# A change to a kernel

A Trainium2 kernel in raw Bass. Each change is traced through the code before it is run; then its result is given, and at the end why.

## The inputs

From the reference program:

~~~python
D_MODEL = 2048
BATCH = 1
SEQ = 512
DEPTH = 1
MEM_LEN = 256
EPS = 1e-6
HG_HEADS = 6
HG_DK = 128
HG_DV = 128
HG_WIDTH = HG_HEADS * HG_DK
HG_CHUNK = 64
DIL_GROUPS = ((128, 1), (512, 4), (2048, 16))
DIL_HEADS_PER_GROUP = 4
DIL_HEADS = DIL_HEADS_PER_GROUP * len(DIL_GROUPS)
DIL_HEAD_DIM = 64
DIL_WIDTH = DIL_HEADS * DIL_HEAD_DIM
DIL_QBLOCK = 128
ALIBI_MAX = 8.0
MEM_HEADS = 4
MEM_HEAD_DIM = 128
MEM_WIDTH = MEM_HEADS * MEM_HEAD_DIM
N_BRANCH = 3
MIX_WIDTH = HG_WIDTH + DIL_WIDTH + MEM_WIDTH
N_IN = 5 * HG_WIDTH + 3 * DIL_WIDTH + MEM_WIDTH + N_BRANCH * D_MODEL
PEER_HEADS = 8
PEER_NKEYS = 128
PEER_N_EXPERTS = PEER_NKEYS * PEER_NKEYS
PEER_HALF = 128
PEER_QDIM = 2 * PEER_HALF
PEER_TOPK = 16
PEER_TBLOCK = 64
kernel_name = "hybrid_hgrn2_dilated_mem_peer_encoder"
_drawn_inputs = setup_inputs
def setup_inputs(seed: int = 0) -> dict:
    key = jax.random.key(seed)
    ks = jax.random.split(key, 20)
    f32 = jnp.float32
    def nrm(k, shape, scale):
        return jax.random.normal(k, shape, f32) * scale
    D = D_MODEL
    return {
        "x": nrm(ks[0], (BATCH, SEQ, D), 1.0),
        "mem": nrm(ks[1], (BATCH, MEM_LEN, D), 1.0),
        "g_mix": 1.0 + nrm(ks[2], (DEPTH, D), 0.02),
        "w_in": nrm(ks[3], (DEPTH, D, N_IN), D ** -0.5),
        "b_gate": nrm(ks[4], (DEPTH, N_BRANCH * D), 0.02),
        "lb_fwd_logits": nrm(ks[5], (DEPTH + 1, HG_WIDTH), 0.1),
        "lb_bwd_logits": nrm(ks[6], (DEPTH + 1, HG_WIDTH), 0.1),
        "g_hgrn": 1.0 + nrm(ks[7], (DEPTH, HG_DV), 0.02),
        "w_mem_kv": nrm(ks[8], (DEPTH, D, 2 * MEM_WIDTH), D ** -0.5),
        "g_mem": 1.0 + nrm(ks[9], (DEPTH, D), 0.02),
        "w_up": nrm(ks[10], (DEPTH, MIX_WIDTH, D), MIX_WIDTH ** -0.5),
        "w_out": nrm(ks[11], (DEPTH, D, D), D ** -0.5),
        "g_ffn": 1.0 + nrm(ks[12], (DEPTH, D), 0.02),
        "w_peer_q": nrm(ks[13], (DEPTH, D, PEER_HEADS * PEER_QDIM), D ** -0.5),
        "peer_sub_keys": nrm(ks[14], (DEPTH, 2, PEER_NKEYS, PEER_HALF), PEER_HALF ** -0.5),
        "peer_u": nrm(ks[15], (DEPTH, PEER_N_EXPERTS, D), D ** -0.5),
        "peer_v": nrm(ks[16], (DEPTH, PEER_N_EXPERTS, D), 0.5),
        "g_final": 1.0 + nrm(ks[17], (D,), 0.02),
    }
def setup_inputs(seed=0):
    import zlib
    import numpy as np
    out = dict(_drawn_inputs(seed))
    spreads = {}
    factors = {'b_gate': 5.08, 'g_hgrn': 14.327, 'g_mem': 7.655, 'g_final': 7.988, 'g_ffn': 3.147}
    for name, (base, spread) in spreads.items():
        noise = np.random.default_rng([zlib.crc32(name.encode()), seed]).standard_normal(out[name].shape)
        drawn = base * np.exp(spread * noise) if base else spread * noise
        out[name] = __import__('jax').numpy.asarray(drawn.astype(out[name].dtype))
    for name, factor in factors.items():
        out[name] = (out[name] * factor).astype(out[name].dtype)
    return out
~~~

## The kernel

This version passes the check below. Parts that the changes do not touch are left out, as marked.

~~~python
from contextlib import ExitStack
import concourse.bass as bass
from concourse import mybir
ALU = mybir.AluOpType
ACT = mybir.ActivationFunctionType
F32 = mybir.dt.float32
F32R = mybir.dt.float32r
U32 = mybir.dt.uint32
I32 = mybir.dt.int32
AX_X = mybir.AxisListType.X
P = 128
D = 2048
KT = D // P
T = 512
TT = T // P
MEM = 256
# ... lines 17 to 21 left out
MH = 4
# ... lines 23 to 26 left out
HT = 8
# ... lines 28 to 30 left out
N_KV = 2 * MH
N_MQ = MH
# ... lines 33 to 40 left out
C_MQ = N_KV
# ... lines 42 to 45 left out
C_OUT = C_UP + KT
C_PQ = C_OUT + KT
# ... lines 48 to 75 left out
C_ID, C_ONE, C_DM = 0, P, 2 * P
C_SCAN = C_DM + 3 * DMW
C_IOTA = C_SCAN + TT * (P + 1)
C_IO16 = C_IOTA + P
C_SL = C_IO16 + TOPK
NCONST = C_SL + 12
P_MIX, P_MEM, P_FFN, P_FIN = 0, KT, 2 * KT, 3 * KT
# ... lines 83 to 86 left out
NPRM = P_HG + 1
class Steps:
    def __init__(self, sem, names, base=0):
        self.sem, self.names, self.n = sem, list(names), len(names)
        self.where = {s: k + 1 for k, s in enumerate(self.names)}
        self.base, self.next = base, 0
        assert len(self.where) == self.n
    def done(self, instruction, name):
        assert self.names[self.next % self.n] == name, (self.names[self.next % self.n], name)
        self.next += 1
        instruction.then_inc(self.sem, 1)
    def at(self, name, it=0):
        return it * self.n + (self.base + self.where[name])
    def wait(self, eng, name, it=0):
        eng.wait_ge(self.sem, self.at(name, it))
    def wait_iterations(self, eng, it):
        eng.wait_ge(self.sem, it * self.n + self.base)
def norm_names(r):
# ... lines 105 to 111 stand in the diff
    return act, dve + xn + (lo if r == 1 else [])
def mem_names():
    u = [(h, tt) for h in range(MH) for tt in range(TT)]
    pe = [f"vt{h}" for h in range(MH)] + [f"sc{h}{tt}" for h, tt in u[:2]]
    for k, (h, tt) in enumerate(u):
# ... lines 117 to 123 left out
    for k, (h, tt) in enumerate(u):
# ... lines 125 to 141 left out
    first = len(FIRST_DVE_LOWS)
# ... lines 143 to 159 left out
TRIPLES = [(tt, a) for tt in range(TT) for a in range(2)]
# ... lines 161 to 202 left out
def encoder_block_kernel(nc, x_t, mem_t, const, level_mask, params, sub_keys_t,
                         w_kv, w_in, w_up, w_out, w_pq, w_u, w_v, out_t):
    ctx = ExitStack()
    with ctx:
        def sb(name, shape, dt=F32):
            return ctx.enter_context(nc.sbuf_tensor(name, shape, dt))
        def sem(name):
            return ctx.enter_context(nc.semaphore(name))
# ... lines 211 to 223 left out
        xhi, xlo = x_split[:, 0], x_split[:, 1]
# ... lines 225 to 228 left out
        cst = sb("constants", [P, NCONST])
        lmask = sb("level_masks", [P, 7, P], I32)
        prm = sb("parameters", [P, NPRM])
# ... lines 232 to 234 left out
        arena = sb("arena", [P, WA])
        arena_at = nc.sbuf_base - 4 * WA
        ident = cst[:, C_ID:C_ID + P]
        ones = cst[:, C_ONE:C_ONE + P]
        dist = cst[:, C_DM:C_DM + 3 * DMW].rearrange("p (g w) -> p g w", g=3)
        scan_ones = cst[:, C_SCAN:C_SCAN + TT * (P + 1)]
        iota = cst[:, C_IOTA:C_IOTA + P]
        iota16 = cst[:, C_IO16:C_IO16 + TOPK]
# ... lines 243 to 245 left out
        acc = bank[0:2]
        w_loaded = [sem(f"w_loaded{s}") for s in range(4)]
        w_hi_made = sem("w_hi_made")
# ... lines 249 to 255 stand in the diff
        lb_dve = sem("lower_bound_dve")
        lb_act = sem("lower_bound_act")
        pads_zero = sem("pads_zero")
# ... lines 259 to 315 left out
        squared = [sem(f"squared{r}") for r in range(4)]
        summed = [sem(f"squares_summed{r}") for r in range(4)]
        norm_constants = sem("norm_constants")
# ... lines 319 to 325 stand in the diff
        UP = ["bg", "m1", "m2", "m3", "a1", "a2"]
        up = Steps(sem("merge_dve"), UP, 2 * len(UP))
        tk = Steps(sem("topk_dve"), topk_names(), 1)
# ... lines 329 to 335 left out
            return bank[4] if g == 0 else bank[7][:, P * (g - 1):P * g]
        def mix_tile(k):
            return early(k) if k < HT else hres if k == KT - 1 else late[:, k - HT]
# ... lines 339 to 347 stand in the diff
            n = 1
            for k in shape:
                n *= k
            assert at + n <= WA, (at, shape)
            v = arena[:, at:at + n]
            names = "abcd"[:len(shape)]
            if len(shape) > 1:
                v = v.rearrange(f"p ({' '.join(names)}) -> p {' '.join(names)}",
                                **{k: s for k, s in zip(names[:-1], shape[:-1])})
            return v
        class Area:
            def __init__(self, at=0):
                self.at = at
            def __call__(self, *shape):
                v = carve(self.at, *shape)
# ... lines 363 to 365 left out
                self.at += n
                return v
        a = Area()
# ... lines 369 to 375 stand in the diff
        a = Area()
        qm = a(MH, T)
        vm = a(MT, MH, P)
        pm = a(2, MEM)
        ptm = a(2, MT, P)
        om = a(2, T)
        m_end = a.at
        kvm = carve(KT * T, N_KV, MEM)
        a = Area()
        pd = a(2, 3, T)
        ptd = a(2, TT + 2, P)
        od = a(3, T)
        vp = a(3, 2, TT, P)
        assert a.at <= WA - 11 * T
        gst = carve(WA - 2 * T, 2, T)
        qkv = carve(WA - 2 * T - 9 * T, 3, 3, T)
# ... lines 392 to 481 left out
        rms = [small[:, 24 + TT * r:24 + TT * r + TT] for r in range(4)]
# ... lines 483 to 509 left out
        def _(sp):
# ... lines 511 to 557 left out
            def stream_values(w, first):
# ... lines 559 to 563 left out
                def residual(part):
                    two = slice(2 * part, 2 * part + 2)
                    sp.dma_start(yv[:, two], res_dram[two].rearrange("k p t -> p k t")).then_inc(residual_in[part], 16)
# ... lines 567 to 588 left out
                for n in range(4, KT):
                    low_made(0, n - 4)
                    sp.dma_start(raw[n % 4][:], w[n]).then_inc(w_loaded[n % 4], 16)
                    for part in {4: (0,), 5: (1,), 6: (2, 3), 7: (4,), 8: (5,), 9: (6,), 10: (7,)}.get(n, ()):
                        residual(part)
                with sp.Fori(1, w.shape[0] // KT) as s:
# ... lines 595 to 613 left out
            with sp.Fori(2, PAIRS) as i:
# ... lines 615 to 617 left out
        def _(pool):
            def low_halves(first, end):
                with pool.Fori(first // 4, end // 4) as i:
                    for s in range(4):
                        pool.wait_ge(w_hi_made, 4 * i + (s + 1))
                        nc.gpsimd.tensor_tensor(wlo[s][:], raw[s][:], whi[s][:], ALU.subtract).then_inc(w_lo_made, 1)
            def odd_tiles(r, src, his, lows):
# ... lines 625 to 634 stand in the diff
            def add_gate(tt, e):
                if tt == 0 and e == 0:
                    pool.wait_ge(sparse_index, N_INDEX)
# ... lines 638 to 646 left out
            for k, v in enumerate((extra_numbers[last_tokens, 0], extra_numbers[last_tokens, 1])):
# ... lines 648 to 652 left out
            low_halves(2 * C_V, 2 * C_V + 4)
# ... lines 654 to 668 left out
            def gather_row(n):
# ... lines 670 to 675 left out
                index = extra_index[:, n:n + 1] if e < 0 else v_index[:, e:e + 1]
                nc.gpsimd.indirect_dma_start(rows[:, n % ROW_BUFS], None, v_rows, bass.IndirectOffsetOnAxis(index, 0))\
                    .then_inc(rows_in[n % ROW_BUFS], 16)
            for q in range(2 * NK):
                m = 2 * C_V + 4 + q
                if m < HALVES and not low_by_dve((q + 4) // KT, (q + 4) % KT):
                    pool.wait_ge(w_hi_made, m + 1)
                    nc.gpsimd.tensor_tensor(wlo[m % 4][:], raw[m % 4][:], whi[m % 4][:], ALU.subtract)\
# ... lines 684 to 687 left out
        def _(act):
            A = nc.scalar
            def round_half(q, s, first=False):
                act.wait_ge(w_loaded[s], 16 * q + 16)
                if not first:
                    act.wait_ge(half_done, 4 * q + (s - 3))
                A.activation(whi[s][:], raw[s][:], ACT.Copy).then_inc(w_hi_made, 1)
            def ahead(n, i, per, part):
                m = 2 * n + 4 + part
# ... lines 697 to 710 stand in the diff
                act.sem_inc(s_, 16)
            for s_ in (gates_made, score_saved):
                act.sem_inc(s_, 1)
            act.sem_inc(pair_gelu, 3)
            def square_tile(r, src, k, width):
                n = square_slots(r)
                if k >= n and not (r < 2 and k == KT - 1):
# ... lines 718 to 725 stand in the diff
            def sqrt_table():
                A.activation(small[:, 77:78], ones[:, 0:1], ACT.Sqrt)
# ... lines 728 to 772 stand in the diff
            def gate_store(n, i, per, b, tile):
                act.wait_ge(acc_free, i * per + (n + 3))
                act.dma_start(gate_dram[tile], gst[:, b]).then_inc(gate_out[b], 16)
            for h in range(MH):
                for tt in range(TT):
                    u = (h * TT + tt) % 2
                    md.wait(act, f"nm{h}{tt}")
                    ma.done(A.activation(pm[:, u], bank[2 + u][:, 0:MEM], ACT.Exp, bias=mxs[:, 2 + u:3 + u],
                                         scale=float(P) ** -0.5, accum_out=mxs[:, 4 + u:5 + u]), f"ex{h}{tt}")
                    k = h * TT + tt
                    if k % 2 and k // 2 < 2 * N_MEM_GATES:
                        x = k // 2
                        n = C_MG + x // 2
                        ahead(n, 0, 2, x % 2)
                        if x % 2:
                            g = x // 2
                            chunk_ready(n, 0, 2)
                            gate_chunk_out(n, 0, 2, g % 2, 16 * (g // 2))
                            gate_store(n, 0, 2, g % 2, g)
                if h:
                    md.wait(act, f"ov{h - 1}")
                    act.dma_start(mix_dram[HG + h - 1], om[:, (h - 1) % 2]).then_inc(mem_out[(h - 1) % 2], 16)
            md.wait(act, f"ov{MH - 1}")
            act.dma_start(mix_dram[HG + MH - 1], om[:, (MH - 1) % 2]).then_inc(mem_out[(MH - 1) % 2], 16)
            for i in range(DIL_S):
                first = C_D + i * N_D
                def exponentials(q):
                    u = q % 2
                    dd.wait(act, f"dd{q}", i)
                    da.done(A.activation(ded[u], ddd[u], ACT.Exp), f"ed{q}")
                    for g in range(3):
                        lo, hi = (P * v for v in key_tiles(g, TRIPLES[q][0]))
                        da.done(A.activation(pd[:, u, g, lo:hi], pd[:, u, g, lo:hi], ACT.Exp, bias=dnm[u][:, g:g + 1],
                                             accum_out=dsum[u][:, g:g + 1]), f"ex{q}{g}")
                for c in range(N_DIL):
                    n = first + c
                    ahead(n, 0, 2, 0)
                    if c == 8:
                        exponentials(1)
                    chunk_ready(n, 0, 2)
                    if c == 0:
                        dd.wait_iterations(act, i)
                    A.activation(in_order(qkv[:, c // 3, c % 3]), by_class(acc[n % 2]), ACT.Copy,
                                 scale=0.125 if c < 3 else 1.0).then_inc(acc_free, 1)
                    ahead(n, 0, 2, 1)
                    if c == 7:
                        exponentials(0)
                for q in range(len(TRIPLES)):
                    for g in range(1, 3):
                        dp.wait(act, f"pt{q}2", i)
                        da.done(A.activation(ptd[:, q % 2, TT - 1 + g], dil_turned(g), ACT.Copy), f"ev{q}{g}")
                    x = q // 2
                    n = first + N_DIL + x
                    ahead(n, 0, 2, q % 2)
                    if q % 2:
                        chunk_ready(n, 0, 2)
# ... lines 829 to 843 left out
            def hg_head(p, v, last=False):
# ... lines 845 to 847 left out
                for c in range(N_HGC - 1):
# ... lines 849 to 852 left out
                    if c == 0:
                        hd.wait_iterations(act, i)
                        A.activation(hq, a_[:], ACT.Copy).then_inc(acc_free, 1)
                    elif c == 1:
                        A.activation(hv, a_[:], ACT.Copy).then_inc(acc_free, 1)
                    else:
                        A.activation(hf[:, c - 2], a_[:], ACT.Sigmoid).then_inc(acc_free, 1)
# ... lines 860 to 864 left out
                for x in range(2 * N_HG_GATES + 2):
# ... lines 866 to 874 left out
                    if x == 1:
                        chunk_ready(n, p, per)
                        A.activation(hgt, acc[n % 2][:], ACT.Copy)
                        A.activation(hsg, acc[n % 2][:], ACT.Sigmoid).then_inc(acc_free, 1)
# ... lines 879 to 922 left out
            def mix_high(k):
# ... lines 924 to 927 left out
                A.activation(xhi[:, k], mix_tile(k), ACT.Copy).then_inc(mix_hi, 1)
# ... lines 929 to 958 left out
            for k in range(KT):
# ... lines 960 to 962 left out
                A.activation(xhi[:, k], merged[:, k], ACT.Copy).then_inc(merged_hi, 1)
                if k == HT - 1:
                    ahead(C_UP + 1, E2, 2, 1)
            def out_tile(u, i, last):
# ... lines 967 to 971 left out
                act.wait_ge(summed[2], 2 * i + u + 1)
                act.wait_ge(out_read, 2 * i + u + 3)
                act.dma_start(res_dram[2 * i + u], y[:, 2 * i + u]).then_inc(residual_out, 16)
                A.activation(square_slot(2, u, T), y[:, 2 * i + u], ACT.Square).then_inc(squared[2], 1)
# ... lines 976 to 982 left out
            act.wait_ge(half_done, 2 * C_PQ)
            for k in range(KT):
                norm_hi(2, y[:, k], k, xhi[:, k])
            norm[2][1].wait(act, f"lo{KT - 2}")
            odd_low[2].wait(act, f"lo{KT - 1}")
# ... lines 988 to 991 left out
            def query_chunk(u, i):
                chunk_ready(C_PQ + u, i, 2)
                A.activation(qpt[:, u], acc[u][:], ACT.Copy).then_inc(acc2_free, 1)
# ... lines 995 to 1007 left out
            def expert_chunk(c, i, per, beside=None, after=None, staging=eg):
# ... lines 1009 to 1017 left out
                A.activation(staging[:, u], acc[n % 2][:], ACT.Gelu).then_inc(acc2_free, 1)
# ... lines 1019 to 1031 left out
            def operand_hi(i, u, name):
# ... lines 1033 to 1041 left out
                A.activation(whi[operand_slot(u, name)][:], operand_source(name), ACT.Copy).then_inc(pair_hi, 1)
            def last_chunk_ahead(c, names, beside=None):
# ... lines 1044 to 1048 left out
                A.activation(eg[:, c % 2], acc[c % 2][:], ACT.Gelu).then_inc(acc2_free, 1)
# ... lines 1050 to 1052 left out
            def quarter_sums_hi():
                for k, n in enumerate(("t1", "t2", "t4")):
                    act.wait_ge(t_step, T_READY[k])
                    A.activation(operand_t[n][:, :, 0], summed_t[n], ACT.Copy).then_inc(t_hi, 1)
            def third_sum_hi():
                act.wait_ge(half_done, 2 * (C_U + PAIRS_FROM) - 1)
                A.activation(xhi[:, 0:HT, TH:T], xlo[:, 0:HT, 0:TH], ACT.Copy).then_inc(t_hi, 1)
                act.wait_ge(t_hi, 4)
                for k in range(2):
                    A.activation(xlo[:, 4 * k:4 * k + 4, 0:TH], t3_parts[k], ACT.Copy).then_inc(t_hi, 1)
# ... lines 1063 to 1070 left out
            def hidden(s, k, half):
                act.wait_ge(hid_product, 8 * s + (k + 1))
                A.activation(xhi[:, 8 * half + k, 0:TV], product_at(s, k), ACT.Copy).then_inc(hid_hi, 1)
# ... lines 1074 to 1078 left out
            def value_hi(s):
                act.wait_ge(w_loaded[s], 16 * (2 * C_V // 4) + 16)
                act.wait_ge(pair_done, 7 * PAIRS - 3 + s)
                A.activation(whi[s][:], raw[s][:], ACT.Copy).then_inc(w_hi_made, 1)
            def pair(i, u, last=False):
                a, b, c, d = PAIR_BANKS[u % 2]
                def done(j):
                    act.wait_ge(pair_done, 28 * i + (7 * u + j))
# ... lines 1087 to 1090 left out
                def copy(into, of):
                    A.activation(into, bank[of][:], ACT.Copy).then_inc(pair_copied, 1)
# ... lines 1093 to 1143 left out
            def sub_block(s, par, prepare, more):
                for x in range(KT):
                    if prepare and x in prepared_at(s):
# ... lines 1147 to 1150 left out
                        elif more:
# ... lines 1152 to 1155 left out
                    if isinstance(s, int) and s == 15:
                        if x == 0:
                            act.wait_ge(rows_added, E_SLOTS + P)
                            for c in range(4):
                                A.activation(saved[:, T * c:T * c + T], bank[4 + c], ACT.Copy).then_inc(sparse_saved, 1)
                        if x < KT - 4:
                            round_half((2 * C_V + KT * s + x + 4) // 4, (x + 4) % 4)
                        act.wait_ge(y_added, KT * s + x + 1)
                        square_tile(3, yv, x, T)
                    elif isinstance(s, int):
                        m = 2 * C_V + KT * s + x + 4
                        round_half(m // 4, m % 4)
                    else:
                        round_half((s - par) * 4 + m // 4, m % 4)
            for s in range(2):
                sub_block(s, s, True, True)
            with act.Fori(1, 7) as i:
# ... lines 1173 to 1175 left out
            sqrt_table()
            sub_block(15, 1, False, False)
            norm_root(3, T)
            for k in range(0, KT, 2):
                norm[3][1].wait(act, f"xn{k + 1}")
# ... lines 1181 to 1183 left out
        def _(dve):
# ... lines 1185 to 1191 left out
            dve.sem_inc(pair_lo, 7)
            V.memset(one_over_d, 1.0 / D).then_inc(norm_constants, 1)
            V.memset(epsilon, EPS).then_inc(norm_constants, 1)
# ... lines 1195 to 1208 stand in the diff
            mx = lbs[:, 48:60].rearrange("p (d h) -> p d h", d=2)
            sm = lbs[:, 60:72].rearrange("p (d h) -> p d h", d=2)
            count = [0]
# ... lines 1212 to 1220 left out
            for d in range(2):
                for l in range(2):
                    link(V.tensor_tensor(sh[:, d, l], lgt[:, d, l], mx[:, d], ALU.subtract))
            def norm_rest(r, src, width, gcol, his=None, lows=None):
                na_, nd_ = norm[r]
                b = norm_bank(r)[:, 0:width]
# ... lines 1227 to 1233 stand in the diff
                for k in range(KT):
                    nd_.done(V.scalar_tensor_tensor(src[:, k], src[:, k], prm[:, gcol + k:gcol + k + 1],
                                                    b, ALU.mult, ALU.mult), f"xn{k}")
# ... lines 1237 to 1249 stand in the diff
            link(V.reciprocal(sm, sm))
            for d in range(2):
# ... lines 1252 to 1262 stand in the diff
                md.done(V.tensor_copy(vm[:, :, h, :], bank[4 + h % 2][:, 0:MEM].rearrange("p (a b) -> p a b", a=MT)),
                        f"vm{h}")
            def save_output(h):
# ... lines 1266 to 1270 left out
            def mem_maximum(k):
                if k < len(units):
                    n, u = "%d%d" % units[k], k % 2
                    mp.wait(dve, f"sc{n}")
                    md.done(V.reduce_max(mxs[:, u:u + 1], bank[2 + u][:, 0:MEM], AX_X), f"mx{n}")
# ... lines 1276 to 1278 left out
            def mem_weights(k):
                if k < len(units):
                    n, u = "%d%d" % units[k], k % 2
                    ma.wait(dve, f"ex{n}")
                    md.done(V.reciprocal(mxs[:, 6 + u:7 + u], mxs[:, 4 + u:5 + u]), f"rc{n}")
# ... lines 1284 to 1288 left out
            for k, (h, tt) in enumerate(units):
                mem_weights(k + 1)
                mp.wait(dve, f"pt{h}{tt}")
                md.done(V.tensor_copy(ptm[:, k % 2], bank[4 + k % 2][:, 0:MEM].rearrange("p (a b) -> p a b", a=MT)),
# ... lines 1293 to 1297 left out
            dve.wait_ge(masks_in, 32)
# ... lines 1299 to 1329 left out
            for i in range(DIL_S):
# ... lines 1331 to 1338 left out
                def maxima(q):
                    tt, a_ = TRIPLES[q]
                    u = q % 2
                    for g in range(3):
                        lo, hi = (P * v for v in key_tiles(g, tt))
# ... lines 1344 to 1355 left out
                def weights(q):
# ... lines 1357 to 1366 left out
                    for g in range(3):
                        lo, hi = (P * v for v in key_tiles(g, TRIPLES[q][0]))
# ... lines 1369 to 1399 left out
            def hg_head(pair, v, last=False):
                i = 2 * pair + v
                hd.done(V.tensor_copy(hpar, lbt[:, i]), "par")
                for d in range(2):
                    dve.wait_ge(acc_free, pair * (2 * N_H) + (C_H + N_H * v + 2 + d + 3))
# ... lines 1405 to 1488 left out
                ha.wait(dve, "sqrt", i)
                hd.done(V.reciprocal(hr, hr), "rcp")
                hd.wait(dve, "rcp", i)
# ... lines 1492 to 1495 left out
            def mix_low(k):
                dve.wait_ge(mix_hi, k + 1)
                V.tensor_tensor(xlo[:, k], mix_tile(k), xhi[:, k], ALU.subtract).then_inc(mix_lo, 1)
# ... lines 1499 to 1507 left out
            def merged_low(k):
                dve.wait_ge(merged_hi, k + 1)
                V.tensor_tensor(xlo[:, k], merged[:, k], xhi[:, k], ALU.subtract).then_inc(merged_lo, 1)
            def merge_tile(u, i, last=False):
# ... lines 1512 to 1519 left out
                if last:
                    V.memset(nrm, 0.0).then_inc(summed[2], 1)
# ... lines 1522 to 1540 left out
            def residual_tile(u, i, last=False):
# ... lines 1542 to 1544 left out
                V.tensor_tensor(y[:, 2 * i + u], xres[:, u], acc[u][:], ALU.add).then_inc(out_read, 1)
                if not last:
                    dve.wait_ge(squared[2], 2 * i + (u + 1))
                    dve.wait_ge(summed[2], 2 * i + (u + 1))
                    V.tensor_tensor(nrm, nrm, square_slot(2, u, T), ALU.add).then_inc(summed[2], 1)
# ... lines 1550 to 1557 left out
            with dve.Fori(0, PH) as i:
# ... lines 1559 to 1600 left out
                tk.done(V.tensor_scalar(plo, pos, 15, None, ALU.bitwise_and), "lo")
                tk.wait(dve, "lo", i)
# ... lines 1603 to 1618 left out
            V.reciprocal(brcp, bsum).then_inc(gate_soft, 1)
# ... lines 1620 to 1671 left out
            for k, n in enumerate(("t1", "t2", "t4")):
                dve.wait_ge(t_hi, k + 1)
                V.tensor_tensor(operand_t[n][:, :, 1], summed_t[n], operand_t[n][:, :, 0], ALU.subtract).then_inc(t_lo, 1)
            def third_sum_low():
                for k in range(2):
                    dve.wait_ge(t_hi, 5 + k)
                    V.tensor_tensor(xlo[:, 4 * k:4 * k + 4, TH:T], t3_parts[k], xlo[:, 4 * k:4 * k + 4, 0:TH],
                                    ALU.subtract).then_inc(t_lo, 1)
# ... lines 1680 to 1697 left out
            def operand_lo(i, u, name):
                dve.wait_ge(pair_hi, operand_number(i, u, name))
                s = operand_slot(u, name)
                V.tensor_tensor(wlo[s][:], operand_source(name), whi[s][:], ALU.subtract).then_inc(pair_lo, 1)
# ... lines 1702 to 1711 left out
                def done(j):
                    dve.wait_ge(pair_done, 28 * i + (7 * u + j))
# ... lines 1714 to 1812 left out
            def value_low_half(n):
                m = 2 * C_V + n
                dve.wait_ge(w_hi_made, m + 1)
                V.tensor_tensor(wlo[m % 4][:], raw[m % 4][:], whi[m % 4][:], ALU.subtract).then_inc(value_low, 1)
            for s in range(16):
                for x in range(KT):
# ... lines 1819 to 1844 left out
                    if s == 15 and x < KT - 1:
                        sum_tile(3, x, T)
            norm_rest(3, yv, T, P_FIN)
        @block.tensor
        def _(pe):
            M = nc.tensor
            def pe_loop(first, end):
                return nc.Fori(first, end, engines=bass.OrderedEngineSet([mybir.EngineType.PE]), hint_back_edge=True)
            def half(m, s, out, tiles, k0, first, last, his=xhi, los=xlo, ready=None, width=T, low=None):
# ... lines 1854 to 1857 left out
                for k in tiles:
                    if ready is not None:
                        ready(k0 + k)
                    h, l = (v[:, k0 + k] if width == T else v[:, k0 + k, 0:width] for v in (his, los))
                    f, e = first and k == tiles[0], last and k == tiles[-1]
# ... lines 1863 to 1866 left out
            def chunk_half(n, i, per, x, width=T, halves=1, **operands):
                s = (2 * n + x) % 4
                ins = half(i * (2 * per) + (2 * n + x), s, acc[n % 2][:, 0:width], list(range(8)), 8 * x, x == 0,
                           x == 1, **operands)
                if halves:
                    ins.then_inc(half_done, halves)
            def first_pair(n, ready, **operands):
                for x, u, halves in ((0, 0, 1), (0, 1, 0), (1, 0, 2), (1, 1, 1)):
                    chunk_half(n + u, 0, 2, x, halves=halves, ready=None if u else ready, **operands)
            def take_acc(n, i, per):
                pe.wait_ge(acc_free, i * per + (n + 1))
            def take_acc2(n, i, per):
                pe.wait_ge(acc2_free, i * per + (n - C_PQ + 1))
            def mean_of_squares(r, width, sums):
                last = square_slot(r, KT - 1, width)
# ... lines 1882 to 1888 stand in the diff
            def spread(r, width):
                norm[r][1].wait(pe, "rcp")
                for tt in range(width // P):
                    ins = M.matmul(norm_bank(r)[:, P * tt:P * tt + P], rms[r][:, tt:tt + 1].broadcast_to([P, P]), ident,
                                   start=True, stop=True)
                ins.then_inc(means, 1)
            def chunk(n, i, per, ready=None):
                for x in range(2):
# ... lines 1897 to 1923 stand in the diff
                for m in range(MT):
                    ins = M.transpose(bank[4 + h % 2][:, P * m:P * m + P], kvm[:, MH + h, P * m:P * m + P], ident)
                mp.done(ins, f"vt{h}")
            units = [(h, tt) for h in range(MH) for tt in range(TT)]
            def mem_scores(k):
# ... lines 1929 to 1931 left out
                mp.done(M.matmul(bank[2 + k % 2][:, 0:MEM], qm[:, h, P * tt:P * tt + P], kvm[:, h],
# ... lines 1933 to 1944 left out
            for k, (h, tt) in enumerate(units):
                u = k % 2
                if k % 2 == 0 and k // 2 < 2 * N_MEM_GATES:
# ... lines 1948 to 1950 left out
                    chunk_half(n, 0, 2, x)
# ... lines 1952 to 1962 left out
            for i in range(DIL_S):
                first = C_D + i * N_D
                def scores_of(q):
                    tt, a_ = TRIPLES[q]
                    r = slice(64 * a_, 64 * a_ + 64)
                    for g in range(3):
                        lo, hi = (P * v for v in key_tiles(g, tt))
# ... lines 1970 to 1973 left out
                def values_turned(g):
                    pe.wait_ge(acc_free, first + 6 + g + 3)
# ... lines 1976 to 1980 left out
                for c in range(N_DIL):
# ... lines 1982 to 1984 left out
                    if c == 6:
                        dd.wait_iterations(pe, i)
                        md.wait(pe, f"ov{MH - 1}")
                        pe.wait_ge(acc_free, first + 5 + 3)
# ... lines 1989 to 1994 left out
                for q, (tt, a_) in enumerate(TRIPLES):
# ... lines 1996 to 2000 left out
                    for g in range(3):
# ... lines 2002 to 2004 left out
                        lo, hi = key_tiles(g, tt)
# ... lines 2006 to 2015 left out
                    if a_:
                        if tt >= 2:
                            dd.wait(pe, f"od{tt - 2}", i)
                        for g in range(3):
                            lo, hi = key_tiles(g, tt)
# ... lines 2021 to 2091 left out
            pe.wait_ge(acc_free, C_UP + 2)
# ... lines 2093 to 2111 left out
            first_pair(C_OUT, lambda k: pe.wait_ge(merged_lo, k + 1))
# ... lines 2113 to 2257 left out
def kernel(**inputs):
# ... lines 2259 to 2286 left out
    const, mask = _constants()
    prm = np.concatenate([cols(a["g_mix"][0]), cols(a["g_mem"][0]), cols(a["g_ffn"][0]), cols(a["g_final"]),
# ... lines 2289 to 2308 left out
~~~

## The check

Each version is built for the chip and then run in the instruction-level simulator with its race detector on. The run must end, and the outputs must be finite and agree with the reference within bounds. A version can fail by a data race, a semaphore race, a deadlock, NaN or inf, wrong values, a read of memory that it has not written, or a refusal by the build. The simulator fills memory that was never written with NaN and refuses most reads of bytes that still belong to an earlier tile.

## Change 1, to the kernel above

~~~diff
--- before.py
+++ after.py
@@ -105,7 +105,9 @@
     act = ["sqrt"] + [f"hi{k}" for k in range(KT)]
     xn, lo = [f"xn{k}" for k in range(KT)], [f"lo{k}" for k in range(KT)]
     dve = ["rcp"]
-    if r in (0, 2):
+    if r == 0:
+        return ["sqrt"], dve
+    if r == 2:
         for k in range(0, KT, 2):
             dve += [xn[k], xn[k + 1], lo[k]]
         return act, dve
@@ -249,7 +251,11 @@
         w_lo_made = sem("w_lo_made")
         half_done = sem("half_done")
         acc_free = sem("acc_free")
+        params_in = sem("params_in")
         consts_in = sem("consts_in")
+        mem_hi = sem("memory_hi")
+        mem_lo = sem("memory_lo")
+        kv_scaled = sem("keys_and_values_scaled")
         masks_in = sem("masks_in")
         mem_in = [sem(f"mem_in{b}") for b in range(2)]
         x_in = [sem(f"x_in{b}") for b in range(2)]
@@ -319,7 +325,7 @@
         means = sem("means_of_squares")
         norm = [tuple(Steps(sem(f"norm_{e}{r}"), n) for e, n in zip(("act", "dve"), norm_names(r)))
                 for r in range(4)]
-        odd_low = {r: Steps(sem(f"norm_pool{r}"), [f"lo{k}" for k in range(1, KT, 2)]) for r in (0, 2)}
+        odd_low = {r: Steps(sem(f"norm_pool{r}"), [f"lo{k}" for k in range(1, KT, 2)]) for r in (2,)}
         mp, md, ma = (Steps(sem(f"mem_{e}"), n) for e, n in zip(("pe", "dve", "act"), mem_names()))
         dp, dd, da = (Steps(sem(f"dil_{e}"), n, b) for e, n, b in zip(("pe", "dve", "act"), dil_names(), (0, 1, 0)))
         hp, hd, ha = (Steps(sem(f"hg_{e}"), n, b) for e, n, b in zip(("pe", "dve", "act"), hg_names(), (0, 1, 0)))
@@ -339,9 +345,11 @@
         def square_slot(r, k, width):
             if k < KT - 1 and r < 2:
                 return bank[2 + k % 4][:, 0:width]
-            return nsq[:, k % 2, 0:width]
+            return nsq[:, 0 if r == 0 else k % 2, 0:width]
         def square_slots(r):
             return 4 if r < 2 else 2
+        def square_sum(r):
+            return mem_nrm if r == 0 else nrm
         def norm_bank(r):
             return bank[7 - r % 2]
         def carve(at, *shape):
@@ -369,7 +377,7 @@
         src_x = a(KT, T)
         src_mem = a(KT, MEM)
         nsq = a(2, T)
-        a(2, T)
+        mem_nrm = a(2, T)[:, 0]
         nrm = a(T)
         mhi = xlo[:, :, 0:MEM]
         mlo = xlo[:, :, MEM:2 * MEM]
@@ -625,10 +633,8 @@
                 for k in range(1, KT, 2):
                     norm[r][0].wait(pool, f"hi{k}")
                     odd_low[r].done(nc.gpsimd.tensor_tensor(lows[:, k], src[:, k], his[:, k], ALU.subtract), f"lo{k}")
-            low_halves(0, 4)
-            odd_tiles(0, src_mem, mhi, mlo)
             assert 2 * C_PQ % 4 == 0
-            low_halves(4, 2 * C_PQ + 4)
+            low_halves(0, 2 * C_PQ + 4)
             odd_tiles(2, y, xhi, xlo)
             low_halves(2 * C_PQ + 4, 2 * (C_U + PAIRS_FROM))
             gate_values = gates_dram.rearrange("j i (t o) -> (j i t) o", o=1)
@@ -697,14 +703,12 @@
                 round_half(i * (per // 2) + m // 4, m % 4)
             def chunk_ready(n, i, per):
                 act.wait_ge(half_done, i * (2 * per) + (2 * n + 2))
+            act.dma_start(prm[:], params).then_inc(params_in, 16)
             for b in range(2):
                 act.dma_start(src_mem[:, HT * b:HT * b + HT], mem_t[:, HT * b:HT * b + HT]).then_inc(mem_in[b], 16)
             act.dma_start(cst[:, 0:C_DM], const[:, 0:C_DM]).then_inc(consts_in, 16)
-            act.dma_start(prm[:], params).then_inc(consts_in, 16)
             for b in range(2):
                 act.dma_start(src_x[:, HT * b:HT * b + HT], x_t[:, HT * b:HT * b + HT]).then_inc(x_in[b], 16)
-            act.dma_start(cst[:, C_DM:NCONST], const[:, C_DM:NCONST]).then_inc(masks_in, 16)
-            act.dma_start(lmask[:], level_mask).then_inc(masks_in, 16)
             act.sem_inc(acc_free, 2)
             act.sem_inc(acc2_free, 2)
             for s_ in (*gate_out, dil_out, hg_out, *gelu_out):
@@ -718,8 +722,8 @@
                     act.wait_ge(summed[r], k - n + 1)
                 A.activation(square_slot(r, k, width), src[:, k], ACT.Square).then_inc(squared[r], 1)
             def norm_root(r, width):
-                act.wait_ge(means, 2 * r + 1)
-                if r == 0:
+                act.wait_ge(means, (3, 1)[r] if r < 2 else 2 * r + 1)
+                if r == 1:
                     act.wait_ge(norm_constants, 2)
                 norm[r][0].done(A.activation(rms[r][:, 0:width // P], norm_bank(r)[:, 0:width // P], ACT.Sqrt,
                                              bias=epsilon), "sqrt")
@@ -728,45 +732,56 @@
             def norm_hi(r, src, k, out):
                 norm[r][1].wait(act, f"xn{k}")
                 norm[r][0].done(A.activation(out, src, ACT.Copy), f"hi{k}")
-            for k in range(KT):
-                if k % HT == 0:
-                    round_half(0, k // HT, first=True)
-                    act.wait_ge(mem_in[k // HT], 16)
-                square_tile(0, src_mem, k, MEM)
-            act.wait_ge(consts_in, 32)
-            sqrt_table()
-            for s in range(2, 4):
-                round_half(0, s, first=True)
-            norm_root(0, MEM)
-            for k in range(KT):
-                norm_hi(0, src_mem[:, k], k, mhi[:, k])
             act.wait_ge(lb_dve, 6)
             A.activation(lbs[:, 24:48], lbs[:, 0:24], ACT.Exp).then_inc(lb_act, 1)
-            act.wait_ge(summed[0], KT - 1)
-            norm[0][1].wait(act, f"lo{KT - 2}")
-            odd_low[0].wait(act, f"lo{KT - 1}")
+            act.wait_ge(params_in, 16)
+            for k in range(KT):
+                if k in (0, 3, 8, 13):
+                    round_half(0, (0, 3, 8, 13).index(k), first=True)
+                if k % HT == 0:
+                    act.wait_ge(mem_in[k // HT], 16)
+                A.activation(mhi[:, k], src_mem[:, k], ACT.Copy, scale=prm[:, P_MEM + k:P_MEM + k + 1]).then_inc(mem_hi, 1)
+            def x_squares(first, end):
+                for k in range(first, end):
+                    if k % HT == 0:
+                        act.wait_ge(x_in[k // HT], 16)
+                    square_tile(1, src_x, k, T)
+            def memory_squares(first, end):
+                act.wait_ge(summed[1], KT - 1)
+                for k in range(first, end):
+                    square_tile(0, src_mem, k, MEM)
+            act.wait_ge(consts_in, 16)
             for c in range(N_KV):
+                ahead(c, 0, 2, 0)
+                if c < 4:
+                    x_squares((0, 6, 10, 13)[c], (6, 10, 13, KT)[c])
+                if c == 3:
+                    sqrt_table()
                 if c == 4:
                     norm_root(1, T)
-                ahead(c, 0, 2, 0)
+                    memory_squares(0, 5)
+                if c == 7:
+                    memory_squares(10, KT)
                 chunk_ready(c, 0, 2)
                 A.activation(kvm[:, c], acc[c % 2][:, 0:MEM], ACT.Copy).then_inc(acc_free, 1)
                 ahead(c, 0, 2, 1)
-                if c < 3:
-                    for k in range((0, 6, 11)[c], (6, 11, KT)[c]):
-                        if k % HT == 0:
-                            act.wait_ge(x_in[k // HT], 16)
-                        square_tile(1, src_x, k, T)
+                if c == 3:
+                    act.dma_start(cst[:, C_DM:NCONST], const[:, C_DM:NCONST]).then_inc(masks_in, 16)
+                    act.dma_start(lmask[:], level_mask).then_inc(masks_in, 16)
+                    act.wait_ge(mem_lo, KT)
                 if c >= 4:
-                    for k in range(4 * c - 16, 4 * c - 12):
+                    for k in range((0, 3, 8, 13)[c - 4], (3, 8, 13, KT)[c - 4]):
                         norm_hi(1, src_x[:, k], k, xhi[:, k])
+                if c == 6:
+                    memory_squares(5, 10)
             norm[1][1].wait(act, f"lo{KT - 1}")
-            with act.Fori(0, N_MQ // 2) as i:
-                for u in range(2):
-                    ahead(C_MQ + u, i, 2, 0)
-                    chunk_ready(C_MQ + u, i, 2)
-                    A.activation(qm[:, 2 * i + u], acc[u][:], ACT.Copy).then_inc(acc_free, 1)
-                    ahead(C_MQ + u, i, 2, 1)
+            for c in range(N_MQ):
+                ahead(C_MQ + c, 0, 2, 0)
+                if c == 2:
+                    norm_root(0, MEM)
+                chunk_ready(C_MQ + c, 0, 2)
+                A.activation(qm[:, c], acc[c % 2][:], ACT.Copy).then_inc(acc_free, 1)
+                ahead(C_MQ + c, 0, 2, 1)
             def gate_chunk_out(n, i, per, b, waited):
                 act.wait_ge(gate_out[b], waited + 16)
                 A.activation(gst[:, b], acc[n % 2][:], ACT.Copy).then_inc(acc_free, 1)
@@ -1195,14 +1210,12 @@
             def sum_tile(r, k, width):
                 dve.wait_ge(squared[r], k + 1)
                 if k == 0:
-                    V.tensor_copy(nrm[:, 0:width], square_slot(r, 0, width)).then_inc(summed[r], 1)
+                    V.tensor_copy(square_sum(r)[:, 0:width], square_slot(r, 0, width)).then_inc(summed[r], 1)
                 else:
                     dve.wait_ge(summed[r], k)
-                    V.tensor_tensor(nrm[:, 0:width], nrm[:, 0:width], square_slot(r, k, width), ALU.add)\
+                    V.tensor_tensor(square_sum(r)[:, 0:width], square_sum(r)[:, 0:width], square_slot(r, k, width), ALU.add)\
                         .then_inc(summed[r], 1)
-            for k in range(KT - 1):
-                sum_tile(0, k, MEM)
-            dve.wait_ge(consts_in, 32)
+            dve.wait_ge(params_in, 16)
             lgt = prm[:, P_LBF:P_LBF + 24].rearrange("p (d l h) -> p d l h", d=2, l=2)
             sh = lbs[:, 0:24].rearrange("p (d l h) -> p d l h", d=2, l=2)
             ex = lbs[:, 24:48].rearrange("p (d l h) -> p d l h", d=2, l=2)
@@ -1227,7 +1240,10 @@
                 n = width // P
                 na_.wait(dve, "sqrt")
                 nd_.done(V.reciprocal(rms[r][:, 0:n], rms[r][:, 0:n]), "rcp")
-                dve.wait_ge(means, 2 * r + 2)
+                if r == 1:
+                    for k in range(5):
+                        sum_tile(0, k, MEM)
+                dve.wait_ge(means, 2 if r == 1 else 2 * r + 2)
                 def lo(k):
                     na_.wait(dve, f"hi{k}")
                     nd_.done(V.tensor_tensor(lows[:, k], src[:, k], his[:, k], ALU.subtract), f"lo{k}")
@@ -1237,13 +1253,23 @@
                     if r in odd_low and k % 2:
                         lo(k - 1)
                 if r == 1:
+                    for k in range(5, KT - 1):
+                        sum_tile(0, k, MEM)
                     for k in range(KT):
                         if k % HT == 0:
                             dve.wait_ge(half_done, 2 * N_KV - 1 + k // HT)
                         lo(k)
-            dve.wait_ge(mem_in[0], 16)
-            dve.wait_ge(mem_in[1], 16)
-            norm_rest(0, src_mem, MEM, P_MEM, mhi, mlo)
+            for k in range(KT):
+                if k % HT == 0:
+                    dve.wait_ge(mem_in[k // HT], 16)
+                dve.wait_ge(mem_hi, k + 1)
+                V.scalar_tensor_tensor(mlo[:, k], src_mem[:, k], prm[:, P_MEM + k:P_MEM + k + 1], mhi[:, k],
+                                       ALU.mult, ALU.subtract).then_inc(mem_lo, 1)
+            for k in range(KT - 1):
+                sum_tile(1, k, T)
+            dve.wait_ge(x_in[0], 16)
+            dve.wait_ge(x_in[1], 16)
+            norm_rest(1, src_x, T, P_MIX, xhi, xlo)
             dve.wait_ge(lb_act, 1)
             for d in range(2):
                 link(V.tensor_tensor(sm[:, d], ex[:, d, 0], ex[:, d, 1], ALU.add))
@@ -1252,11 +1278,12 @@
                 link(V.tensor_tensor(lbt[:, :, 2 * d], ex[:, d, 0], sm[:, d], ALU.mult))
             for d in range(2):
                 link(V.tensor_scalar(lbt[:, :, 2 * d + 1], lbt[:, :, 2 * d], -1.0, 1.0, ALU.mult, ALU.add))
-            for k in range(KT - 1):
-                sum_tile(1, k, T)
-            dve.wait_ge(x_in[0], 16)
-            dve.wait_ge(x_in[1], 16)
-            norm_rest(1, src_x, T, P_MIX, xhi, xlo)
+            norm[0][0].wait(dve, "sqrt")
+            norm[0][1].done(V.reciprocal(rms[0][:, 0:MEM // P], rms[0][:, 0:MEM // P]), "rcp")
+            dve.wait_ge(means, 4)
+            dve.wait_ge(acc_free, N_KV + 2)
+            for c in range(N_KV):
+                V.tensor_tensor(kvm[:, c], kvm[:, c], norm_bank(0)[:, 0:MEM], ALU.mult).then_inc(kv_scaled, 1)
             V.memset(early_b[:], 0.0).then_inc(zeros_made, 1)
             for h in range(MH):
                 mp.wait(dve, f"vt{h}")
@@ -1882,7 +1909,7 @@
                 pe.wait_ge(summed[r], sums)
                 pe.wait_ge(squared[r], KT)
                 for tt in range(width // P):
-                    for s, part in enumerate((nrm, last)):
+                    for s, part in enumerate((square_sum(r), last)):
                         ins = M.matmul(norm_bank(r)[:, tt:tt + 1], part[:, P * tt:P * tt + P], one_over_d,
                                        start=(s == 0), stop=(s == 1))
                 ins.then_inc(means, 1)
@@ -1897,27 +1924,29 @@
                     chunk_half(n, i, per, x, ready=ready)
             def tiles_split(r):
                 return lambda k: (odd_low[r] if r in odd_low and k % 2 else norm[r][1]).wait(pe, f"lo{k}")
-            pe.wait_ge(consts_in, 32)
-            pe.wait_ge(norm_constants, 2)
-            mean_of_squares(0, MEM, KT - 1)
-            spread(0, MEM)
             for c in range(N_KV):
                 take_acc(c, 0, 2)
                 if c == 1:
-                    first_pair(0, tiles_split(0), width=MEM, his=mhi, los=mlo)
+                    first_pair(0, lambda k: pe.wait_ge(mem_lo, k + 1), width=MEM, his=mhi, los=mlo)
                 for x in range(2 if c > 1 else 0):
                     chunk_half(c, 0, 2, x, MEM, his=mhi, los=mlo)
                     if c == 4 and x == 0:
                         spread(1, T)
                 if c == 3:
+                    pe.wait_ge(consts_in, 16)
+                    pe.wait_ge(norm_constants, 2)
                     mean_of_squares(1, T, KT - 1)
             for c in range(N_MQ):
                 take_acc(C_MQ + c, 0, 2)
                 if c == 1:
                     first_pair(C_MQ, tiles_split(1))
-                elif c > 1:
-                    chunk(C_MQ + c, 0, 2)
+                    mean_of_squares(0, MEM, KT - 1)
+                for x in range(2 if c > 1 else 0):
+                    chunk_half(C_MQ + c, 0, 2, x)
+                    if c == 3 and x == 0:
+                        spread(0, MEM)
             pe.wait_ge(acc_free, C_MG + 2)
+            pe.wait_ge(kv_scaled, N_KV)
             for h in range(MH):
                 if h >= 2:
                     md.wait(pe, f"vm{h - 2}")
~~~

### Trace

1. Hunks in order.
- `norm_names`: r=0 shrinks to `["sqrt"]`, `["rcp"]`.
- New semaphores `params_in`, `mem_hi`, `mem_lo`, `kv_scaled`.
- `odd_low` keeps only r=2.
- `square_slot` last tile of r=0 goes to `nsq[:, 0]`; `square_sum(0)` is `mem_nrm`.
- Arena: the anonymous `a(2, T)` is named `mem_nrm`, no growth.
- Pool: `odd_tiles(0, ...)` goes; `low_halves` merges.
- ACT: `params` loaded first; mask DMAs moved to c==3; `means` thresholds permuted; `mhi` made with a scale from `prm`; x squares over c 0..3; memory squares over c 4, 6 and 7; the memory-query loop unrolled.
- DVE: sums by `square_sum`; `mlo` in one fused op; `kvm` scaled at the end by bank 7.
- PE: first pair waits `mem_lo`; `mean_of_squares(0)` and `spread(0)` move into the C_MQ loop; `kv_scaled` waited before the transposes.

2. Does the `means` permutation agree with PE? PE increments in the order `mean_of_squares(1)` 1, `spread(1)` 2, `mean_of_squares(0)` 3, `spread(0)` 4. ACT waits `(3, 1)[r]`, DVE waits 2 for r=1 and 4 for the kvm scale. For r=2 they stay 5 and 6. Each matches.

3. Can the start stall? PE `first_pair(0, ...)` needs `acc_free` 1 and 2, given by `act.sem_inc(acc_free, 2)`, then `mem_lo` k+1. DVE makes `mem_lo` from `mem_hi`, and ACT makes all 16 `mem_hi` before c=0. DVE's earlier work waits only for `params_in` and its own `lb_dve` steps. At c=0 ACT's `ahead` rounds half 4, waiting `half_done` 4·1+(0−3)=1, met by half 0. `x_squares(0, 6)` at k=4 waits `summed[1]` 1, and DVE reaches `sum_tile(1, 0)` after the `mlo` loop. `chunk_ready(0)` wants 2, and `first_pair` jumps from 1 to 3 after halves 0, 2 and 1. No cycle up to here.

4. Middle trip c=4. `ahead(4, 0, 2, 0)`: m=12, so `half_done` ≥ 12−3=9, which is half 8, chunk 4 x=0. PE's `take_acc(4)` needs `acc_free` 5, i.e. initial 2 plus three evacuations (kvm 0, 1, 2). `norm_root(1, T)` needs `means` 1, which PE gave after chunk 3. `spread(1, T)` sits after half 8 and needs DVE's `rcp`, which needs "sqrt" from ACT. DVE then does five memory sums, which need `memory_squares(0, 5)`; ACT issues them right after the root. No deadlock. At c=6 squares 5..9 follow the norm_hi of tiles 8..12, and all xn precede DVE's later sums, so that order holds too.

5. PSUM slots: memory squares reuse banks 2..5. `memory_squares` waits `summed[1]` 15, so every x square held there has been read; within r=0, k from 4 to 14 waits `summed[0]` k−3. `nsq[:, 0]` and `nsq[:, 1]` differ for the two last tiles. `mem_nrm` and `nrm` are separate arena areas. These are clean.

6. Legality: the `mlo` op has one [P,1] scalar and SBUF tensors. The kvm scale has one SBUF and one PSUM input, within the Trainium skill's PSUM page limit of one PSUM tensor input for VectorE.

7. Memory squares used to run before any kvm was written; now they run after. Does `src_mem` survive until then? From the printed arena code: `a = Area()` starts at 0, `src_x = a(KT, T)` takes 16·512 = 8192 words, so `src_mem = a(KT, MEM)` spans 8192..12287, tile k at 8192+256k. `kvm = carve(KT * T, N_KV, MEM)` begins at 8192 as well, chunk c at 8192+256c. So `kvm[:, c]` is exactly the storage of `src_mem[:, c]`. No hunk changes the carve.

8. Is the early overwrite safe for `mlo`? `kvm[:, 0]` waits `half_done` 2, hence 3, hence half 1, which needs `mem_lo` 16. Yes; only the squares remain as late readers.

9. Run the squares. ACT writes `kvm[:, 0]`..`kvm[:, 3]` at c=0..3. At c==4 `memory_squares(0, 5)` reads `src_mem[:, 0..4]`: tiles 0..3 are now projections, tile 4 is still memory. At c==6, after `kvm[:, 6]`, `memory_squares(5, 10)` reads tiles 5 and 6 as projections, 7..9 intact. At c==7, tiles 10..15 are intact. Six of 16 tiles are wrong. The projections are memory times `g_mem` (about 7.7) through weights of scale D^-0.5, variance near 59 against 1. The mean of squares becomes roughly (6·59+10)/16 ≈ 23, so kvm would be scaled by about 0.21 instead of about 1. Finite, far from the reference.

10. Is the read of the overwritten tile ordered behind its write? The write of `kvm[:, 3]` raises `acc_free` to 6. ACT's waits before it reads `src_mem[:, 3]`: `w_loaded[3]` 48 and `w_loaded[0]` 64, `half_done` 8 and 9, `mem_lo` 16, `means` 1, `norm_constants`, `summed[1]` 15, `summed[0]`. `half_done` 9 carries only `acc_free` 5, that is `kvm[:, 2]`; `means` 1 comes after chunk 3, earlier still; `summed[1]` 15 rests on x squares that ACT issued before `kvm[:, 3]`. None shows that `kvm[:, 3]` completed. The same holds at c=6: `ahead(6, 0, 2, 1)` waits 14, half 13, which carries `acc_free` 7, not 9.

11. Does the same engine order it? Program order on a pipelined engine does not by itself: the Trainium skill's VectorE page reports same-engine stale reads, including a ScalarE case, without a semaphore. The printed code behaves accordingly: `act.wait_ge(t_hi, 4)` on ACT waits on ACT's own increment, and DVE waits `summed[r]` k on its own sum. Several ACT instructions stand between here, so the data would probably land; a detector that goes by semaphores would still see an unordered write and read.

12. The rest, briefly. `kv_scaled` 8 gates the transposes and score matmuls; DVE waits `acc_free` N_KV+2=10 before scaling, all eight evacuations. The `masks_in` count stays 32.

13. Weighing: the aliasing of `kvm` with `src_mem` is certain. It gives an unordered ACT write and read of `kvm[:, 3]` at c=4, met while running, and wrong scales for keys and values, seen only at the comparison. The race is forecast as first; if the detector takes ACT's own order as enough, wrong values follow instead.

Verdict before the run: it fails with a data race (chance of passing: 4 in 100).

### Result

The version failed with a data race.

~~~text
RaceCondition: Single-core race (core 0)
READ(arena) without proper synchronization with prior op WRITE(arena) which is Activation instruction #55, but this READ is only synchronized with Activation instructions through #53.
Prior Instruction I-4477 : ACT Activation wait:S[half_done]>=8 out=[dt.float32@arena_set+8960:[[15400, 128], [1, 256]]] in=[dt.float32@banks_set+512:[[4096, 128], [1, 256]], 0, 1, 0] func=ActivationFunctionType.Copy  update:S[acc_free]++1
Current Instruction I-4494 : ACT Activation out=[dt.float32@banks_set+2560:[[4096, 128], [1, 256]]] in=[dt.float32@arena_set+8960:[[15400, 128], [1, 256]], 0, 1, 0] func=ActivationFunctionType.Square  update:S[squared0]++1
~~~

## Trying a fix

Steps 7, 9 and 10 found this. The prior write, I-4477 (`half_done` >= 8, output at arena+8960), is `kvm[:, 3]`; the current read, I-4494, is the Square of `src_mem[:, 3]` at c == 4. The memory squares must precede every `kvm` evacuation, with their sums ahead of the x sums.

~~~diff
--- before.py
+++ after.py
@@ -747,8 +747,7 @@
                         act.wait_ge(x_in[k // HT], 16)
                     square_tile(1, src_x, k, T)
-            def memory_squares(first, end):
-                act.wait_ge(summed[1], KT - 1)
-                for k in range(first, end):
-                    square_tile(0, src_mem, k, MEM)
+            for k in range(KT):
+                square_tile(0, src_mem, k, MEM)
+            act.wait_ge(summed[0], KT - 1)
             act.wait_ge(consts_in, 16)
             for c in range(N_KV):
@@ -760,7 +759,4 @@
                 if c == 4:
                     norm_root(1, T)
-                    memory_squares(0, 5)
-                if c == 7:
-                    memory_squares(10, KT)
                 chunk_ready(c, 0, 2)
                 A.activation(kvm[:, c], acc[c % 2][:, 0:MEM], ACT.Copy).then_inc(acc_free, 1)
@@ -773,6 +769,4 @@
                     for k in range((0, 3, 8, 13)[c - 4], (3, 8, 13, KT)[c - 4]):
                         norm_hi(1, src_x[:, k], k, xhi[:, k])
-                if c == 6:
-                    memory_squares(5, 10)
             norm[1][1].wait(act, f"lo{KT - 1}")
             for c in range(N_MQ):
@@ -1241,7 +1235,4 @@
                 na_.wait(dve, "sqrt")
                 nd_.done(V.reciprocal(rms[r][:, 0:n], rms[r][:, 0:n]), "rcp")
-                if r == 1:
-                    for k in range(5):
-                        sum_tile(0, k, MEM)
                 dve.wait_ge(means, 2 if r == 1 else 2 * r + 2)
                 def lo(k):
@@ -1254,6 +1245,4 @@
                         lo(k - 1)
                 if r == 1:
-                    for k in range(5, KT - 1):
-                        sum_tile(0, k, MEM)
                     for k in range(KT):
                         if k % HT == 0:
@@ -1266,4 +1255,6 @@
                 V.scalar_tensor_tensor(mlo[:, k], src_mem[:, k], prm[:, P_MEM + k:P_MEM + k + 1], mhi[:, k],
                                        ALU.mult, ALU.subtract).then_inc(mem_lo, 1)
+            for k in range(KT - 1):
+                sum_tile(0, k, MEM)
             for k in range(KT - 1):
                 sum_tile(1, k, T)
~~~

All sixteen squares now read `src_mem` before `kvm[:, 0]` is written, and `summed[0]` 15 orders the reads of the eight aliased tiles before those writes. The same wait frees banks 2 to 5 for the x squares. The sums need only `squared[0]`, so no circular wait arises; `nsq[:, 0]` and `mem_nrm` keep the result until `mean_of_squares(0)`. The main risk is a second fault in left-out lines that the race hid. Chance of passing: 82 in 100.

The patched version passed the check.

The run confirms that squares and sums placed before the copies pass the check; the patched version was not run on a chip. The patch cures the fault, but orders more than the shared storage asks: all the memory squares and fifteen sums come before the first key and value copy. "The memory squares must precede every `kvm` evacuation" is too strong: tiles 8 to 15 are never covered, each of tiles 0 to 7 is covered only by the copy of its own number, and a separate `kvm` would need no such order. The sums need more than `squared[0]`: each after the first waits for the one before it, and all stand behind DVE's `mlo` loop, which waits for `mem_in` and `mem_hi`. ACT raises every `mem_hi` before the squares, so there is still no circular wait. No hunk was tested alone.

## Why change 1 failed

The message supplies the deciding rule: a later read on the same engine still needs synchronization with the write. Before the change no such read existed: ACT squared all the memory tiles, and waited for `summed[0]` at KT - 1, before its first `kvm` copy, so the shared storage was harmless.

A chip would be harmed as well (not run): whichever way the reported pair falls, tiles 0 to 2 are proven overwritten before their squares, so the memory's norm is computed in part from projections.

The trace in hindsight. Steps 7 and 10 decided it: the shared base 8192, and `acc_free` 5 reaching only `kvm[:, 2]`. Step 10's list of waits holds one false item: `square_tile` first waits on `summed[0]` at k = 4, so that wait does not come before the read of `src_mem[:, 3]`; the step's conclusion stands without it. The step also undercounts what `means` 1 and `half_done` 9 carry: before `means` 1 PE waits for `squared[1]` at KT, which proves ACT's last x square, later than `kvm[:, 2]`. Only the `sqrt_table` activation stands between that square and the copy to `kvm[:, 3]`, which fits the message's #53 and #55. Recounted: half 8 gives 9, half 13 gives 14, `acc_free` 9 would be needed for `kvm[:, 6]`, and the overwritten tiles are 0 to 3, 5 and 6, six in all. The result settles step 11's doubt: the detector does not take ACT's own order as enough. The wrong scales of step 9 remain not run; in the patched version `kvm` still covers tiles 0 to 7 of `src_mem`, but the squares read them first. Its pass also fits step 3's finding of no deadlock at the start, although ACT now waits there for the memory sums too.

To carry over. When a change moves reads of a buffer later, compute the address range of every carve in the same arena and check whether an output now written before those reads covers it. If it does and the reads want the old contents, order them before that write or give the output its own storage; a wait that proves the write complete would quiet this race and leave the values wrong. Where a read wants the new contents, find the semaphore value that proves the write complete, on the same engine too.
